# A change to a kernel

A Trainium2 kernel in raw Bass. Each change is traced through the code before it is run; then its result is given, and at the end why.

## The inputs

From the reference program:

~~~python
D_MODEL = 1024
BATCH = 1
SEQ = 256
DEPTH = 2
CHUNK = 64
EXPAND = 2
D_INNER = EXPAND * D_MODEL
POOL_WINDOWS = (2, 4, 8, 16)
N_POOL_GROUPS = len(POOL_WINDOWS)
POOL_GROUP = D_INNER // N_POOL_GROUPS
HGRN_HEAD_DIM = 128
HGRN_HEADS = D_INNER // HGRN_HEAD_DIM
N_MIXERS = 2
N_POOL_LAYERS = (DEPTH + 1) // 2
N_HGRN_LAYERS = DEPTH // 2
EPS = 1e-6
DEPTH_2 = 1
GRID_W = 64
CTX_LEN = 256
HEAD_DIM = 64
ATT_W = D_MODEL // 2
NA_HEADS = ATT_W // HEAD_DIM
NA_ROWS_MAX = 8
NA_COLS = 16
NA_QCOLS = 16
SG_W = D_MODEL // 4
SG_GROUPS = 4
SG_CHUNK = 128
CV_W = D_MODEL // 4
CV_GROUPS = 4
CV_KERNEL = 31
MIX_W = ATT_W + SG_W + CV_W
N_IN = 3 * ATT_W + 2 * SG_W + 2 * CV_W
D_FF = 256 * ((8 * D_MODEL // 3 + 255) // 256)
FFN_KERNEL = 3
NEG_INF = -1e30
_drawn_inputs = setup_inputs
def setup_inputs(seed=0):
    out = dict(first_inputs(seed))
    for name, value in second_inputs(seed + 1).items():
        if name != "x":
            out[name + "_2"] = value
    return out
def setup_inputs(seed=0):
    import zlib
    import numpy as np
    out = dict(_drawn_inputs(seed))
    spreads = {}
    factors = {'norm1_g_2': 5.311,
     'na_rpb_2': 8.0,
     'sg_norm_g_2': 8.0,
     'sg_norm_b_2': 24.314,
     'sg_b_2': 4.881,
     'cv_b_2': 64.0,
     'cv_norm_g_2': 57.764,
     'cv_norm_b_2': 180.524,
     'norm2_g_2': 3.556,
     'ffn_conv_b_2': 23.274}
    for name, (base, spread) in spreads.items():
        noise = np.random.default_rng([zlib.crc32(name.encode()), seed]).standard_normal(out[name].shape)
        drawn = base * np.exp(spread * noise) if base else spread * noise
        out[name] = __import__('jax').numpy.asarray(drawn.astype(out[name].dtype))
    for name, factor in factors.items():
        out[name] = (out[name] * factor).astype(out[name].dtype)
    return out
~~~

## The kernel

This version passes the check below. Parts that the changes do not touch are left out, as marked.

~~~python
from contextlib import ExitStack, contextmanager
import concourse.bass as bass
from concourse import mybir
P = 128
TOK = 256
D = 1024
KD = D // P
INNER = 2048
KI = INNER // P
HEADS = KI
ATT = 512
NA_HEADS = 8
DFF = 2816
KF = DFF // P
GRID = 64
TAPS = 31
SLAB = 4096
EPS = 1e-6
# ... lines 19 to 22 left out
I32 = mybir.dt.int32
# ... lines 24 to 27 left out
class Signal:
    def __init__(self, nc, stack, name):
        self.sem = stack.enter_context(nc.semaphore(name))
# ... lines 31 to 33 left out
    def on(self, instruction, k=1):
        instruction.then_inc(self.sem, k)
        self.count += k
        return (self.sem, self.offset + self.count)
# ... lines 38 to 41 left out
def _build(nc, h, out, stack):
    pe, act, dve, pool, sp = nc.tensor, nc.scalar, nc.vector, nc.gpsimd, nc.sync
    stack.enter_context(nc.allow_non_contiguous_dma(reason="short rows of parameters"))
    base = (nc.sbuf_base + 63) // 64 * 64
    top = [base]
    def at(offset, name, shape, dt=F32):
        return nc.alloc_sbuf_tensor_at(name, [P] + shape, dt, offset=offset)
# ... lines 49 to 53 left out
    def fixed(name, shape, dt=F32):
        t = at(top[0], name, shape, dt)
        top[0] += size(shape, dt)
        return t
    class Region:
        def __init__(self, nbytes):
# ... lines 60 to 62 left out
            self.next = self.start
        def restart(self, skip=0):
            self.next = self.start + skip
        def new(self, name, shape, dt=F32):
            t = at(self.next, name, shape, dt)
            self.next += size(shape, dt)
            assert self.next <= self.end, (name, self.next - self.end)
            return t
    raw = [fixed(f"raw{j}", [SLAB]) for j in range(2)]
    w_hi = [fixed(f"w_hi{j}", [SLAB], F32R) for j in range(2)]
    w_lo = [fixed(f"w_lo{j}", [SLAB], F32R) for j in range(2)]
    XT = fixed("XT", [KD, TOK])
    XH = fixed("XH", [KD, TOK], F32R)
    XL = fixed("XL", [KD, TOK], F32R)
    ident = fixed("ident", [P])
    ones = fixed("ones", [P])
    block64 = fixed("block64", [P])
    sel8 = fixed("sel8", [15])
    table = [fixed(f"table{n}", [w]) for n, w in enumerate((128, 116, 88))]
    mod = fixed("mod", [48])
    mod_ctx = fixed("mod_ctx", [16])
    silu_c = fixed("silu_c", [16])
    lb = fixed("lb", [4, KI])
    gain = fixed("gain", [4, KD])
# ... lines 87 to 92 stand in the diff
    rR = Region(nc.sbuf_usable_end - top[0])
    acc = [stack.enter_context(nc.psum_tensor(f"acc{b}", [P, 512], F32)) for b in range(4)]
    misc = [stack.enter_context(nc.psum_tensor(f"misc{b}", [P, 512], F32)) for b in range(4)]
    def sig(name):
        return Signal(nc, stack, name)
    raw_in = [sig(f"raw_in{j}") for j in range(2)]
# ... lines 99 to 102 left out
    acc_free = [sig(f"acc_free{b}") for b in range(4)]
    V, A, G, T = (sig(n) for n in ("vector_step", "scalar_step", "pool_step", "tensor_step"))
    step_of = {V: dve, A: act, G: pool, T: pe}
    chains = (V, A, G, T)
    def wait(eng, *tokens):
        for t in tokens:
            if t is not None:
                eng.wait_ge(t[0], t[1])
    def v(f, *after, **k):
        wait(dve, *after)
        return V.on(f())
    def a(f, *after):
        wait(act, *after)
        return A.on(f())
    def g(f, *after):
        wait(pool, *after)
        return G.on(f())
    def latest(chain):
        return (chain.sem, chain.offset + chain.count)
# ... lines 122 to 124 left out
        before = [c.count for c in chains]
# ... lines 126 to 135 left out
    def view(t, offset, *dims):
        whole = t[:, :] if len(t.shape) == 2 else t[:, :, :]
        return bass.AP(whole.tensor, offset, [list(whole.ap[0])] + [list(d) for d in dims])
    def load(pair, j, src, first=False):
        if not first:
            for done in (lo_done, lo_pool):
                sp.wait_ge(done.sem, 2 * pair + j + 1)
# ... lines 143 to 145 left out
        for part in parts:
            wide = part.shape[2]
            sp.dma_start(dst[:, :, c:c + wide], part).then_inc(raw_in[j].sem, 64 * wide // n)
            c += wide
    def split(pair, j, tiles_before, width=SLAB):
# ... lines 151 to 153 left out
        half, part = width // 2, width // 8 * 3
        for c in (slice(0, half), slice(half, width)):
            act.activation(w_hi[j][:, c], raw[j][:, c], ACT.Copy).then_inc(hi_done.sem, 1)
        for eng, halves_done, c, done in ((pool, 1, slice(0, part), lo_pool), (dve, 2, slice(part, width), lo_done)):
            eng.wait_ge(hi_done.sem, 4 * pair + 2 * j + halves_done)
            eng.tensor_tensor(w_lo[j][:, c], raw[j][:, c], w_hi[j][:, c].bitcast(F32),
                              ALU.subtract).then_inc(done.sem, 1)
# ... lines 161 to 163 left out
    def slab_ready(pair, j):
        for done in (lo_done, lo_pool):
            pe.wait_ge(done.sem, 2 * pair + j + 3)
    def project(q, b, w, cols, X, K):
        pe.wait_ge(acc_free[b].sem, q + 1)
# ... lines 169 to 175 left out
    def project_tokens(q, b, w, cols, width, X, K, half, at_col=0, first=True, last=True):
        if first:
            pe.wait_ge(acc_free[b].sem, q + 1)
# ... lines 179 to 189 left out
    def freed(q, b, instruction):
        instruction.then_inc(acc_free[b].sem, 1)
        return (acc_free[b].sem, q + 2)
# ... lines 193 to 212 left out
        both = (3 - j) * INNER + i * 2 * P
# ... lines 214 to 218 left out
        return w_down[:, :, bass.ds(n * P, P)]
    s_x, s_par, s_ctx, s_row, s_pad, s_bias, s_scr = (sig(n) for n in (
        "x_in", "parameters_in", "context_in", "rows_in", "padded_in", "bias_in", "scratch_out"))
    s_ada = [sig(f"ada_in{n}") for n in range(2)]
    rM.restart()
    x_tok = rM.new("x_tok", [2, D])
# ... lines 225 to 236 stand in the diff
    for n, names in enumerate((
            ("norm_g", "pool_scale", "hgrn_lower_bounds", "hgrn_norm_g", "final_g", "c_2", "c_ctx_2",
             "norm1_g_2", "norm2_g_2", "final_norm_g_2"),
            ("ada_b_2", "cv_w_2", "cv_b_2", "cv_norm_g_2", "cv_norm_b_2"),
            ("ffn_conv_w_2", "ffn_conv_b_2"))):
        r = 0
        for name in names:
            src = h[name]
            s = src.shape
# ... lines 246 to 253 stand in the diff
    def param(name, i=0, n=1):
        t, r, k = place[name]
        if isinstance(i, int):
            return table[t][:, r + i:r + i + n]
        return table[t][:, bass.ds(i + r, n)]
    one = g(lambda: pool.memset(ident[:, :], 0.0))
    ident_ok = g(lambda: pool.affine_select(out=ident[:, :], in_=ident[:, :], compare_op=ALU.not_equal, fill=1.0,
                                            base=0, pattern=[[-1, P]], channel_multiplier=1), one)
    ones_ok = v(lambda: dve.memset(ones[:, :], 1.0))
    v(lambda: dve.memset(block64[:, :], 0.0))
    z = v(lambda: dve.memset(sel8[:, :], 0.0))
# ... lines 265 to 270 stand in the diff
    pool.sem_inc(lo_pool.sem, 2)
    m1 = g(lambda: pool.memset(mask_f[:, :, :], 1.0))
    for l in range(7):
        B = 1 << l
        mk = mask_f[:, l, :].rearrange("p (n b) -> p n b", b=B)
        t1 = g(lambda: pool.affine_select(out=mk, in_=mk, compare_op=ALU.is_ge, fill=0.0, base=0,
# ... lines 277 to 284 stand in the diff
            bb = band[:, n, c0:c1]
            b2 = g(lambda: pool.affine_select(out=bb, in_=bb, compare_op=ALU.is_ge, fill=0.0, base=0,
# ... lines 287 to 315 stand in the diff
            t = T.on(m)
# ... lines 317 to 324 stand in the diff
    v(lambda: dve.tensor_tensor(lb[:, 0, :], r0, lb[:, 2, :], ALU.subtract), t)
    t = v(lambda: dve.tensor_tensor(lb[:, 1, :], r1, lb[:, 2, :], ALU.subtract))
    t = a(lambda: act.activation(lb[:, 0:2, :], lb[:, 0:2, :], ACT.Exp, bias=0.0), t)
    t = v(lambda: dve.tensor_tensor(lb[:, 2, :], lb[:, 0, :], lb[:, 1, :], ALU.add), t)
    t = v(lambda: dve.reciprocal(lb[:, 2, :], lb[:, 2, :]), t)
    v(lambda: dve.tensor_tensor(lb[:, 3, :], lb[:, 0, :], lb[:, 2, :], ALU.mult), t)
    t = v(lambda: dve.tensor_tensor(lb[:, 1, :], lb[:, 1, :], lb[:, 2, :], ALU.mult), t)
    t = v(lambda: dve.tensor_tensor(lb[:, 0, :], lb[:, 3, :], lb[:, 1, :], ALU.add), t)
# ... lines 333 to 362 stand in the diff
    sg = at(rM.start + KI * TOK * 4, "sg", [4, TOK])
    rM.restart()
    MH = rM.new("MH", [KF, TOK], F32R)
    ML = rM.new("ML", [KF, TOK], F32R)
    def ada_load(chunk, n, *after):
# ... lines 368 to 370 left out
    def ada(chunk, turn, context):
        read = []
        for n in range(2):
            dve.wait_ge(s_ada[n].sem, 16 * turn + 16)
            for kk in range(4):
                k = 4 * n + kk
                for who in range(1 + context):
                    w, o = ada_raw[n][:, kk, :], ada_acc[:, who, :]
                    s = silu_c[:, 8 * who + k:8 * who + k + 1]
                    if k == 0:
                        t = v(lambda: dve.tensor_scalar(o, w, s, None, ALU.mult), latest(T))
                        summed = [t, t]
                    else:
                        t = v(lambda: dve.scalar_tensor_tensor(out=o, in0=w, scalar=s, in1=o, op0=ALU.mult,
                                                               op1=ALU.add), summed[who])
                    summed[who] = t
            read.append(t)
        return read
    def ada_sum(context, *after):
        wait(pe, *after)
        for who in range(1 + context):
            for n in range(4):
                m = pe.matmul(misc[1][:, 4 * who + n:4 * who + n + 1], ada_acc[:, who, n * P:n * P + P],
                              ones[:, 0:1], start=True, stop=True)
        return T.on(m)
    def ada_store(chunk, context, summed):
        t = summed
        tb, r, _ = place["ada_b_2"]
        for who in range(1 + context):
            dst = (mod, mod_ctx)[who]
            d, bias = dst[:, bass.ds(chunk * 4, 4)], table[tb][:, bass.ds(chunk * 4 + r, 4)]
            t = v(lambda: dve.tensor_tensor(d, misc[1][:, 4 * who:4 * who + 4], bias, ALU.add), t)
    W8 = [weights(j, 8) for j in range(2)]
    W4 = [weights(j, 4, n=512) for j in range(2)]
    W16 = [weights(j, 16) for j in range(2)]
    W22 = [weights(j, KF, n=P) for j in range(2)]
# ... lines 407 to 413 stand in the diff
        for n, src in enumerate((pool_in(grp, 0), pool_in(grp, 1), pool_grp(grp))):
            u = 3 * e + n
            load(3 * i + u // 2, u % 2, src)
        step = [(3 * i + (3 * e + n) // 2, (e + n) % 2) for n in range(3)]
        ahead = [(3 * i + (3 * e + n + 2) // 2, (e + n) % 2) for n in range(3)]
        for b in range(2):
            ada_load(grp, b, latest(V))
        slab_ready(*step[0])
        for b in range(4):
            project_tokens(q, b, W8[step[0][1]], (b // 2) * 256, 256, X, KD, b % 2)
        read = ada(grp, turn, True)
        wait(act, latest(T))
        for b in range(4):
            complete(act, q, b)
            f = (b // 2) * 256
            freed(q, b, act.activation(v_tok[:, b % 2, f:f + 256], acc[b][:, 0:256], ACT.Copy))
# ... lines 430 to 432 left out
        for b in range(4):
            project(q + 1, b, W8[step[1][1]], b * P, X, KD)
            for f in ((0, 1), (2, 3), (), ())[b]:
                wait(pe, *((acc_free[n].sem, q + 2) for n in (2 * (f // 2), 2 * (f // 2) + 1)))
                o = misc[2 + f // 2][:, (f % 2) * TOK:(f % 2) * TOK + TOK]
                pe.matmul(o, v_tok[:, 0, f * P:f * P + P], band[:, bass.ds(grp, 1), 0:TOK],
                          start=True, stop=False)
                m = pe.matmul(o[:, P:TOK], v_tok[:, 1, f * P:f * P + P], band[:, bass.ds(grp, 1), TOK:384],
                              start=False, stop=True)
                if f % 2:
                    pools.append(T.on(m))
# ... lines 444 to 464 left out
        rounded = []
        for b in range(5):
            if b < 4:
                wait(dve, (acc_free[b].sem, q + 3))
                complete(dve, q + 2, b)
                t = freed(q + 2, b, dve.scalar_tensor_tensor(
                    out=sg[:, b, :], in0=acc[b][:, 0:TOK], scalar=param("pool_scale", 4 * grp + b, 1),
                    in1=sg[:, b, :], op0=ALU.mult, op1=ALU.mult))
                rounded.append(a(lambda: act.activation(MH[:, bass.ds(4 * grp + b, 1), :], sg[:, b, :], ACT.Copy), t))
            if b > 0:
                n = bass.ds(4 * grp + b - 1, 1)
                m_ok = v(lambda: dve.tensor_tensor(ML[:, n, :], sg[:, b - 1, :], MH[:, n, :].bitcast(F32),
                                                   ALU.subtract), rounded[b - 1])
        split(*ahead[2], 4 * q + 12)
        ada_store(8 + grp, False, summed)
    with loop(2, V=66, A=12, T=8) as i:
        pool_group(i, 0)
        pool_group(i, 1)
    m_ok = latest(V)
    pair, q = 6, 12
    def out_projection(pair, q, w, gate=None, between=None, **per):
        with loop(2, **per) as i:
            for j in range(2):
# ... lines 488 to 490 left out
                for n in range(2):
                    b = 2 * j + n
                    project(q + i, b, W16[j], n * P, (MH, ML), KI)
                    complete(dve, q + i, b)
                    x = XT[:, bass.ds(4 * i + b, 1), :]
                    freed(q + i, b, dve.tensor_tensor(x, acc[b][:, 0:TOK], x, ALU.add))
# ... lines 497 to 503 stand in the diff
            ada_load(4 + n, b, latest(V))
# ... lines 505 to 519 stand in the diff
    QK = [rM.new(f"QK{j}", [2, TOK]) for j in range(2)]
    DD = [rM.new(f"DD{j}", [2, TOK]) for j in range(2)]
    AT = [rM.new(f"AT{j}", [3, P]) for j in range(2)]
    VT = rM.new("VT", [2, 2 * P])
    sigma = rM.new("sigma", [2, TOK])
    gsig = rM.new("gsig", [2, TOK])
# ... lines 526 to 536 stand in the diff
        for n in range(2):
            pe.matmul(misc[0][:, n * P:n * P + P], kk[:, n * P:n * P + P], qq[:, n * P:n * P + P],
                      start=True, stop=True)
        col = 2 * P
        for l in range(7):
            B = 1 << l
            for n in range(2):
                bank, c = divmod(col, 512)
                lhs = kk[:, n * P:n * P + P] if l == 0 else KQ[:, 2 * l, n * P:n * P + P]
                rhs = view(KQ, (2 * l + 1) * TOK + n * P + B, (2 * B, 64 // B), (1, B))
                o = misc[bank][:, c:c + 64].rearrange("p (n b) -> p n b", b=B)
                pe.matmul(o, lhs, rhs, start=True, stop=True)
                col += 64
        bank, c = divmod(col, 512)
        return T.on(pe.matmul(misc[bank][:, c:c + P], KQ[:, 14, 0:P], KQ[:, 15, P:TOK], start=True, stop=True))
    def score_copies(j):
        md = view(mask_diag, 0, (0, 2), (1, P))
        t = v(lambda: dve.copy_predicated(AT[j][:, 0:3:2, :], md, misc[0][:, 0:2 * P].rearrange("p (n t) -> p n t", n=2)))
        col = 2 * P
        for l in range(7):
            B = 1 << l
            bank, c = divmod(col, 512)
            dims = [(2 * B, 64 // B), (1, B)]
            o = view(AT[j], B, (2 * P, 2), *dims)
            m = view(mask_level, l * 64, (0, 2), (B, 64 // B), (1, B))
            d = misc[bank][:, c:c + P].rearrange("p (n m b) -> p n m b", n=2, b=B)
# ... lines 563 to 565 left out
        bank, c = divmod(col, 512)
        return v(lambda: dve.tensor_copy(AT[j][:, 1, :], misc[bank][:, c:c + P]), t)
    def value_matmuls(j):
        o = misc[3][:, 0:TOK]
# ... lines 570 to 572 left out
    def levels(j, ready):
        for l in range(LEVELS):
            B = 1 << l
            dims = [(2 * B, P // B), (TOK + B, 2), (1, B)]
            src, dec, o = view(QK[j], 0, *dims), view(DD[j], 0, *dims), view(KQ, l * 2 * TOK, *dims)
            made = v(lambda: dve.tensor_tensor(o, src, dec, ALU.mult), ready)
            if l < LEVELS - 1:
                other = view(DD[j], TOK + 2 * B - 1, (2 * B, P // B), (-B, 2), (0, B))
                ready = v(lambda: dve.tensor_tensor(dec, dec, other, ALU.mult))
        return made
    def head(i, j, q0, pair0):
# ... lines 584 to 593 left out
        if j == 0:
            wait(pe, *((acc_free[b].sem, q + 1) for b in (2, 3)))
# ... lines 596 to 624 left out
        for b, ready in zip((2, 3), g_ok):
            wait(dve, ready)
# ... lines 627 to 635 left out
    wait(pe, latest(V), latest(A), *((acc_free[b].sem, q + 1) for b in (2, 3)))
# ... lines 637 to 641 left out
    wait(pe, t, latest(A))
# ... lines 643 to 668 left out
    for n in range(0, HEADS, 2):
        b = (n // 2) % 2
        bank = misc[1 + b]
        wait(pe, read[b])
        for k in range(2):
            m = pe.matmul(bank[:, k * TOK:k * TOK + TOK], L8[0:8, (n + k) % 8, :],
                          R8[0:8, 0, (n // 8) * TOK:(n // 8) * TOK + TOK], start=True, stop=True)
        t = T.on(m)
        both = slice(n + 2, n + 4)
        pv = bank[:, :].rearrange("p (k t) -> p k t", k=2)
        read[b] = t = v(lambda: dve.tensor_tensor(O[:, both, :], O[:, both, :], pv, ALU.mult), t)
        t = v(lambda: dve.tensor_tensor(O[:, both, :], O[:, both, :], SG[:, n:n + 2, :], ALU.mult), t)
        t = a(lambda: act.activation(MH[:, n:n + 2, :], O[:, both, :], ACT.Copy), t)
        m_ok = v(lambda: dve.tensor_tensor(ML[:, n:n + 2, :], O[:, both, :], MH[:, n:n + 2, :].bitcast(F32),
                                           ALU.subtract), t)
    wait(pe, m_ok)
    x_ok = out_projection(pair, q, w_hgrn_out)
    pair, q = pair + 2, q + 2
    rM.restart()
    MIXH = rM.new("MIXH", [8, TOK], F32R)
    MIXL = rM.new("MIXL", [8, TOK], F32R)
    HCH = rM.new("HCH", [KD, TOK], F32R)
    HCL = rM.new("HCL", [KD, TOK], F32R)
    QT = rM.new("QT", [4, TOK])
    CP = rM.new("CP", [2, TOK + TAPS - 1])
    CA = rM.new("CA", [2, TOK])
    U = rM.new("U", [2, TOK])
    rR.restart()
    BIAS = rR.new("BIAS", [2, NA_HEADS, TOK])
    KT = rR.new("KT", [4, 2 * TOK])
    VV = rR.new("VV", [4, ATT])
    VG = rR.new("VG", [2, TOK])
    SR = rR.new("SR", [2, TOK])
    BS = rM.new("BS", [2, P])
    WS = rstd[:, :, :].rearrange("p a (b q) -> p (a b) q", b=2)
    c_tok = at(rM.start, "c_tok", [2, D])
# ... lines 705 to 711 stand in the diff
    scratch = nc.dram_tensor("rpb_padded", (NA_HEADS * 15, P), F32, kind="Internal").ap()
    def cols2(n, width=512):
        return w_in2[:, :, n:n + width]
    load(pair, 0, cols2(2048))
    load(pair, 1, cols2(1536))
    for b in range(4):
        for eng in (sp, pool, act, dve, pe):
            eng.wait_ge(acc_free[b].sem, q + 1)
    sp.dma_start(c_tok[:, :, :], h["ctx_2"][0].rearrange("(a p) n -> p a n", a=2)).then_inc(s_ctx.sem, 16)
# ... lines 721 to 724 left out
    n_rows = 0
    for k, name in enumerate(("sg_norm_g_2", "sg_norm_b_2")):
        sp.dma_start(SR[:, k, :], spread(name, 0, 256, P)).then_inc(s_row.sem, 16)
        n_rows += 16
    for n in range(4):
        sp.dma_start(BS[64 * (n % 2):64 * (n % 2) + 64, n // 2, :], spread("sg_b_2", n * P, P, 64))\
          .then_inc(s_row.sem, 16)
        n_rows += 16
    sp.dma_start(ws_in[:, :, :], h["sg_w_2"][0].rearrange("g p q -> p g q")).then_inc(s_row.sem, 16)
    n_rows += 16
    sp.dma_start(rpb[0:120, :], h["na_rpb_2"].rearrange("a h r c -> (a h r) c")).then_inc(s_pad.sem, 16)
    t = g(lambda: pool.memset(pad[:, :], 0.0))
    back = view(rpb, REL - 1, (-1, REL))
    t = g(lambda: pool.tensor_copy(pad[0:120, 48:48 + REL], bass.AP(back.tensor, REL - 1, [[back.ap[0][0], 120], [-1, REL]])),
          t, (s_pad.sem, 16))
    wait(sp, t)
    sp.dma_start(scratch, pad[0:120, :]).then_inc(s_scr.sem, 16)
    sp.wait_ge(s_scr.sem, 16)
    n_bias = 0
    for r in range(4):
        for r2 in range(4):
            dst = BIAS[64 * (r % 2):64 * (r % 2) + 64, r // 2, :, (3 - r2) * GRID:(4 - r2) * GRID]
            src = bass.AP(scratch.tensor, (r2 - r + 7) * P, [[1, 64], [15 * P, NA_HEADS], [1, GRID]])
            sp.dma_start(dst, src).then_inc(s_bias.sem, 16)
            n_bias += 16
    pool.wait_ge(s_bias.sem, n_bias)
    for a0 in range(2):
        for r in range(2):
            part = BIAS[64 * r:64 * r + 64, a0, :, :].rearrange("p h (r c) -> p (h r) c", c=GRID)
            left, right = part[:, :, 16:64], part[:, :, 0:48]
            t = g(lambda: pool.affine_select(out=left, in_=left, compare_op=ALU.is_ge, fill=-1e30, base=55,
                                             pattern=[[0, 32], [-1, 48]], channel_multiplier=-1))
            bias_ok = g(lambda: pool.affine_select(out=right, in_=right, compare_op=ALU.is_ge, fill=-1e30,
# ... lines 758 to 783 stand in the diff
    cz = v(lambda: dve.memset(CP[:, :, :], 0.0), (s_scr.sem, 16))
    for f in range(2):
        complete(act, q, 2 + f)
        t = freed(q, 2 + f, act.activation(CA[:, f, :], acc[2 + f][:, 0:TOK], ACT.Sigmoid, bias=0.0))
        wait(dve, t, cz)
        complete(dve, q, f)
        gated = freed(q, f, dve.tensor_tensor(CP[:, f, 15:15 + TOK], acc[f][:, 0:TOK], CA[:, f, :], ALU.mult))
# ... lines 791 to 796 stand in the diff
                w, x = param("cv_w_2", 2 * k + f), CP[:, f, k:k + TOK]
                if k == 0:
                    chain[f] = v(lambda: dve.tensor_scalar(CA[:, f, :], x, w, param("cv_b_2", f), ALU.mult,
                                                           ALU.add), (acc_free[f].sem, q + 1), chain[f])
# ... lines 801 to 806 stand in the diff
        m = pe.transpose(misc[3][:, n * P:n * P + P], ws_in[:, n, :], ident[:, :])
    t = T.on(m)
    ws_ok = v(lambda: dve.tensor_copy(WS, misc[3][:, :].rearrange("p (g q) -> p g q", g=4)), t)
    slab_ready(pair, 1)
    for b in range(2):
        project(q, b, W8[1], b * P, X, KD)
    for b in range(2):
        project_tokens(q, 2 + b, W8[1], 256, 256, X, KD, b)
    for b in range(2):
# ... lines 816 to 821 stand in the diff
        t = freed(q, 2 + b, act.activation(VG[:, b, :], acc[2 + b][:, 0:TOK], ACT.Gelu_apprx_tanh, bias=0.0))
        t = v(lambda: dve.bn_stats(stats[:, b, 0:6], VG[:, b, :]), t)
        t = v(lambda: dve.bn_aggr(stats[:, b, 6:8], stats[:, b, 0:6]), t)
        t = v(lambda: dve.tensor_scalar(stats[:, b, 0:1], stats[:, b, 7:8], EPS, None, ALU.add), t)
        t = a(lambda: act.activation(stats[:, b, 1:2], stats[:, b, 0:1], ACT.Sqrt, bias=0.0), t)
        t = v(lambda: dve.reciprocal(stats[:, b, 2:3], stats[:, b, 1:2]), t)
        t = v(lambda: dve.tensor_scalar(VG[:, b, :], VG[:, b, :], stats[:, b, 6:7], stats[:, b, 2:3], ALU.subtract,
                                        ALU.mult), t)
        t = v(lambda: dve.tensor_tensor(VG[:, b, :], VG[:, b, :], SR[:, 0, :], ALU.mult), t)
        vg_ok = v(lambda: dve.tensor_tensor(VG[:, b, :], VG[:, b, :], SR[:, 1, :], ALU.add), t)
# ... lines 832 to 837 stand in the diff
            k_ok = freed(q + who, b, act.activation(KT[:, b, who * TOK:who * TOK + TOK], acc[b][:, 0:TOK], ACT.Copy))
        if who == 0:
            wait(pe, vg_ok, ws_ok)
            for n in range(4):
                for half in range(2):
                    c = (n // 2) * TOK + half * P
                    m = pe.matmul(misc[0][64 * (n % 2):64 * (n % 2) + 64, c:c + P],
                                  VG[:, half, n * 64:n * 64 + 64], WS[:, n, :], start=True, stop=True)
            mixed = T.on(m)
# ... lines 847 to 850 left out
    mv = misc[0][:, :].rearrange("p (f a t) -> p f a t", f=2, a=2)
    uv = U[:, :, :].rearrange("p f (a t) -> p f a t", a=2)
    bsv = view(BS, 0, (P, 2), (0, 2), (1, P))
    t = v(lambda: dve.tensor_tensor(mv, mv, bsv, ALU.add))
    t = v(lambda: dve.tensor_tensor(uv, uv, mv, ALU.mult), t)
    t = a(lambda: act.activation(MIXH[:, 4:6, :], U[:, :, :], ACT.Copy), t)
    v(lambda: dve.tensor_tensor(MIXL[:, 4:6, :], U[:, :, :], MIXH[:, 4:6, :].bitcast(F32), ALU.subtract), t)
    slab_ready(pair + 1, 1)
    for b in range(4):
        project_tokens(q, b, W8[1], 0, 512, (X, HC)[b // 2], KD, b % 2)
        complete(act, q, b)
        v_ok = freed(q, b, act.activation(VV[:, b, :], acc[b][:, :], ACT.Copy))
# ... lines 863 to 866 left out
    for b in range(4):
        project(q, b, W8[0], b * P, X, KD)
# ... lines 869 to 874 left out
    wait(pe, chain[0], chain[1], latest(V))
# ... lines 876 to 885 left out
    for f in range(2):
        t2 = v(lambda: dve.tensor_scalar(CA[:, f, :], CA[:, f, :], param("cv_norm_g_2", f), param("cv_norm_b_2", f),
# ... lines 888 to 897 left out
    scale = 0.125
# ... lines 899 to 913 left out
        S, E = SS[half], EE[half]
# ... lines 915 to 924 left out
    def turn(n, half):
# ... lines 926 to 928 left out
        for k in range(4):
            m = pe.transpose(misc[2 + half][:, k * P:k * P + P], EE[half][:, k * P:k * P + P], ident[:, :])
        e_read[half] = t = T.on(m)
        turned[n, half] = a(lambda: act.activation(
            PT[:, :, half * P:half * P + P], misc[2 + half][:, :].rearrange("p (k t) -> p k t", k=4), ACT.Copy),
            t, pv_done)
    def values(n):
        r0, b = 64 * (n % 2), n // 2
        wait(pe, turned[n, 0], turned[n, 1])
        if n % 2 == 0:
            pe.wait_ge(acc_free[b].sem, q + 1)
        for k in range(4):
            m = pe.matmul(acc[b][r0:r0 + 64, 0:TOK], VV[:, k, n * 64:n * 64 + 64], PT[:, k, :],
                          start=k == 0, stop=k == 3)
        if n % 2 == 0:
            return T.on(m)
# ... lines 945 to 948 left out
    for n in range(NA_HEADS):
        for half in range(2):
# ... lines 951 to 953 left out
        for half in range(2):
            turn(n, half)
        pv_done = values(n)
        if n % 2:
            b = n // 2
            complete(act, q, b)
            t = a(lambda: act.activation(MIXH[:, b, :], acc[b][:, 0:TOK], ACT.Copy))
            wait(dve, t)
# ... lines 962 to 967 stand in the diff
        slab_ready(pr, j)
        for b in range(4):
# ... lines 970 to 978 stand in the diff
        else:
            split(pair + 4, 0, 4 * q + 4)
# ... lines 981 to 997 stand in the diff
        before = latest(V)
        for b in range(4):
            project(q, b, W8[j], b * P, X, KD)
        for f in range(2):
            complete(act, q, f)
            wait(act, before)
            t = freed(q, f, act.activation(GP[:, f, 1:1 + TOK], acc[f][:, 0:TOK], ACT.Copy))
            k = 2 * n + f
            w = [param("ffn_conv_w_2", KF * tap + k, 1) for tap in range(3)]
            t = v(lambda: dve.tensor_scalar(GC[:, f, :], GP[:, f, 0:TOK], w[0], param("ffn_conv_b_2", k, 1),
                                            ALU.mult, ALU.add), t)
            for tap in (1, 2):
                t = v(lambda: dve.scalar_tensor_tensor(out=GC[:, f, :], in0=GP[:, f, tap:tap + TOK], scalar=w[tap],
                                                       in1=GC[:, f, :], op0=ALU.mult, op1=ALU.add), t)
            tt = a(lambda: act.activation(GC[:, f, :], GC[:, f, :], ACT.Silu, bias=0.0), t)
            wait(dve, tt)
            complete(dve, q, 2 + f)
            t = freed(q, 2 + f, dve.tensor_tensor(GC[:, f, :], GC[:, f, :], acc[2 + f][:, 0:TOK], ALU.mult))
        both = bass.ds(2 * n, 2)
        t = a(lambda: act.activation(MH[:, both, :], GC[:, :, :], ACT.Copy), t)
        t = v(lambda: dve.tensor_tensor(ML[:, both, :], GC[:, :, :], MH[:, both, :].bitcast(F32), ALU.subtract), t)
# ... lines 1019 to 1022 left out
    with loop(5, V=14, A=6) as i:
# ... lines 1024 to 1028 left out
    wait(pe, latest(V))
    pair, q = pair + 5, q + 10
    tiles = 4 * q
    def down(i, j, ahead):
# ... lines 1033 to 1035 left out
        pe.wait_ge(acc_free[j].sem, q + i + 1)
        (wh, wl) = W22[j]
        o = acc[j][:, 0:TOK]
# ... lines 1039 to 1044 left out
        x = XT[:, bass.ds(n, 1), :]
        freed(q, j, dve.scalar_tensor_tensor(out=x, in0=acc[j][:, 0:TOK], scalar=mod[:, bass.ds(40 + n, 1)],
                                             in1=x, op0=ALU.mult, op1=ALU.add))
        if ahead:
            split(pair + i + 1, j, tiles + n + 1, KF * P)
    with loop(3) as i:
        down(i, 0, True)
# ... lines 1052 to 1070 stand in the diff
        sp.dma_start(out[0, half * P:half * P + P, :], OT[:, half, :]).then_inc(s_out.sem, 16)
    sp.wait_ge(s_out.sem, 32)
_INS = ["x", "norm_g", "pool_w_in", "pool_w_grp", "pool_scale", "pool_w_out", "hgrn_w_in",
        "hgrn_lower_bounds", "hgrn_norm_g", "hgrn_w_out", "final_g", "c_2", "ctx_2", "c_ctx_2",
        "ada_w_2", "ada_b_2", "norm1_g_2", "w_in_2", "na_rpb_2", "sg_norm_g_2", "sg_norm_b_2",
        "sg_w_2", "sg_b_2", "cv_w_2", "cv_b_2", "cv_norm_g_2", "cv_norm_b_2", "w_out_2",
        "norm2_g_2", "ffn_w_up_2", "ffn_conv_w_2", "ffn_conv_b_2", "ffn_w_down_2",
        "final_norm_g_2"]
def kernel(**inputs):
# ... lines 1080 to 1089 left out
    out = nc.dram_tensor("out_0_dram", (1, TOK, D), F32, kind="ExternalOutput").ap()
# ... lines 1091 to 1093 left out
~~~

## The check

Each version is built for the chip and then run in the instruction-level simulator with its race detector on. The run must end, and the outputs must be finite and agree with the reference within bounds. A version can fail by a data race, a semaphore race, a deadlock, NaN or inf, wrong values, a read of memory that it has not written, or a refusal by the build. The simulator fills memory that was never written with NaN and refuses most reads of bytes that still belong to an earlier tile.

## Change 1, to the kernel above

~~~diff
--- before.py
+++ after.py
@@ -87,6 +87,7 @@
     mask_diag = fixed("mask_diag", [P], U8)
     mask_level = fixed("mask_level", [7, 64], U8)
     rstd = fixed("rstd", [2, TOK])
+    eps = fixed("eps", [2])
     stats = fixed("stats", [2, 8])
     soft = fixed("soft", [2, 4])
     rM = Region(2 * KF * TOK * 4)
@@ -225,12 +226,10 @@
     par = [rM.new(f"par{n}", [P]) for n in range(3)]
     rR.restart()
     band = rR.new("band", [4, 384])
-    iota_i = rM.new("iota_i", [TOK], I32)
-    iota_f = rM.new("iota_f", [TOK])
-    inverse = rM.new("inverse", [TOK])
+    iota_i = rM.new("iota_i", [16], I32)
+    first = rM.new("first", [4, 16])
     mask_f = rM.new("mask_f", [7, 64])
     SQ = rM.new("SQ", [KD, TOK])
-    XN = rM.new("XN", [KD, TOK])
     sp.dma_start(x_tok[:, :, :], h["x"][0].rearrange("(a p) n -> p a n", a=2)).then_inc(s_x.sem, 16)
     place = {}
     n_par = 0
@@ -246,8 +245,7 @@
             flat = {1: "(r c) -> r c", 2: "a (r c) -> (a r) c", 3: "a b (r c) -> (a b r) c"}[len(s)]
             src = src.rearrange(flat, c=P)
             k = src.shape[0]
-            if n_par >= 0:
-                sp.dma_start(par[n][r:r + k, :], src).then_inc(s_par.sem, 16)
+            sp.dma_start(par[n][r:r + k, :], src).then_inc(s_par.sem, 16)
             n_par += 1
             place[name] = (n, r, k)
             r += k
@@ -265,6 +263,7 @@
     v(lambda: dve.memset(block64[0:64, 0:64], 1.0), z)
     v(lambda: dve.memset(block64[64:P, 64:P], 1.0))
     sel_ok = v(lambda: dve.memset(sel8[:, 7:8], 1.0))
+    eps_ok = v(lambda: dve.memset(eps[:, :], EPS))
     for b in range(4):
         dve.sem_inc(acc_free[b].sem, 1)
     dve.sem_inc(lo_done.sem, 2)
@@ -277,8 +276,9 @@
                                           pattern=[[-2 * B, 64 // B], [0, B]], channel_multiplier=1), m1)
         mask_ok = g(lambda: pool.affine_select(out=mk, in_=mk, compare_op=ALU.is_ge, fill=0.0, base=B - 1,
                                                pattern=[[2 * B, 64 // B], [0, B]], channel_multiplier=-1), t1)
-    i1 = g(lambda: pool.iota(iota_i[:, :], pattern=[[1, TOK]], base=1, channel_multiplier=0))
-    b1 = g(lambda: pool.memset(band[:, :, :], 1.0))
+    i1 = g(lambda: pool.iota(iota_i[:, :], pattern=[[1, 16]], base=1, channel_multiplier=0))
+    for n in range(4):
+        b1 = g(lambda: pool.memset(band[:, n, :], 1.0 / (2 << n)))
     for n in range(4):
         w = 2 << n
         for half, (c0, c1) in enumerate(((0, 256), (256, 384))):
@@ -287,29 +287,38 @@
                                               pattern=[[1, c1 - c0]], channel_multiplier=-1), b1)
             b3 = g(lambda: pool.affine_select(out=bb, in_=bb, compare_op=ALU.is_ge, fill=0.0, base=w - 1,
                                               pattern=[[-1, c1 - c0]], channel_multiplier=1), b2)
-    f1 = v(lambda: dve.tensor_copy(iota_f[:, :], iota_i[:, :]), i1, b3, mask_ok)
-    v(lambda: dve.tensor_copy(mask_level[:, :, :], mask_f[:, :, :]))
-    mask2_ok = v(lambda: dve.tensor_copy(mask_diag[:, :], ident[:, :]), ident_ok)
-    for n in range(4):
-        w = 2 << n
-        f2 = v(lambda: dve.tensor_scalar(inverse[:, :], iota_f[:, :], float(w), None, ALU.min), f1)
-        f3 = v(lambda: dve.reciprocal(inverse[:, :], inverse[:, :]), f2)
-        v(lambda: dve.tensor_tensor(band[:, n, 0:256], band[:, n, 0:256], inverse[:, :], ALU.mult), f3)
-        f1 = v(lambda: dve.tensor_tensor(band[:, n, 256:384], band[:, n, 256:384], inverse[:, P:TOK], ALU.mult))
-        for c in (0, 256):
-            f1 = v(lambda: dve.tensor_tensor(band[:, n, c:c + P], band[:, n, c:c + P], ident[:, :], ALU.subtract), f1)
-    band_ok = f1
-    pe.wait_ge(s_par.sem, 16 * n_par)
-    wait(pe, ident_ok)
-    for n, wdt in enumerate((128, 116, 88)):
-        m = pe.transpose(misc[3][:, n * P:n * P + wdt], par[n][0:wdt, :], ident[0:wdt, 0:wdt])
-    par_t = T.on(m)
-    for n, wdt in enumerate((128, 116, 88)):
-        par_ok = v(lambda: dve.tensor_copy(table[n][:, :], misc[3][:, n * P:n * P + wdt]), par_t)
+    def roots(X, sq, ready, bank, *free):
+        for k in range(KD):
+            t = a(lambda: act.activation(sq[:, k, :], X[:, k, :], ACT.Square, bias=0.0), ready[k])
+            wait(pe, t, *(free if k == 0 else ()))
+            m = pe.matmul(misc[bank][:, 0:TOK], ones[:, :], sq[:, k, :], start=k == 0, stop=k == KD - 1)
+        t = T.on(m)
+        a(lambda: act.activation(eps[:, 1:2], eps[:, 0:1], ACT.Sqrt, bias=0.0), eps_ok)
+        t = a(lambda: act.activation(rstd[:, 1, :], misc[bank][:, 0:TOK], ACT.Sqrt, bias=eps[:, 0:1], scale=1.0 / D), t)
+        return v(lambda: dve.reciprocal(rstd[:, 0, :], rstd[:, 1, :]), t)
+    def normed(X, xn, gain_of, ready):
+        return [v(lambda: dve.scalar_tensor_tensor(out=xn[:, k, :], in0=X[:, k, :], scalar=gain_of(k),
+                                                   in1=rstd[:, 0, :], op0=ALU.mult, op1=ALU.mult), ready)
+                for k in range(KD)]
+    def norm_in(X, xn, hi, lo, gain_of, shift_of, ready):
+        rounded, done = [], []
+        for k in range(KD + 2):
+            if k < KD:
+                t = v(lambda: dve.scalar_tensor_tensor(out=xn[:, k, :], in0=X[:, k, :], scalar=gain_of(k),
+                                                       in1=rstd[:, 0, :], op0=ALU.mult, op1=ALU.mult), ready)
+                shift = shift_of(k) if shift_of else 0.0
+                rounded.append(a(lambda: act.activation(hi[:, k, :], xn[:, k, :], ACT.Identity, bias=shift), t))
+            if k > 1:
+                n = k - 2
+                shift = shift_of(n) if shift_of else 0.0
+                done.append(v(lambda: dve.scalar_tensor_tensor(out=lo[:, n, :], in0=xn[:, n, :], scalar=shift,
+                                                               in1=hi[:, n, :].bitcast(F32), op0=ALU.add,
+                                                               op1=ALU.subtract), rounded[n]))
+        return done
     def turn_in(src, dst, arrived, frees):
         wait(pe, arrived, *frees)
         done = []
-        for n, (half, kq) in enumerate(((0, 0), (0, 4), (1, 0), (1, 4))):
+        for n, (half, kq) in enumerate(((0, 0), (1, 0), (0, 4), (1, 4))):
             for k in range(4):
                 m = pe.transpose(misc[n][:, k * P:k * P + P],
                                  src[:, half, (kq + k) * P:(kq + k + 1) * P], ident[:, :])
@@ -317,8 +326,28 @@
             done.append(v(lambda: dve.tensor_copy(
                 dst[:, kq:kq + 4, half * P:half * P + P],
                 misc[n][:, :].rearrange("p (k t) -> p k t", k=4)), t))
-        return done[-1]
-    x_ok = turn_in(x_tok, XT, (s_x.sem, 16), (par_ok,))
+        return [done[1 + 2 * (k // 4)] for k in range(KD)]
+    x_ok = turn_in(x_tok, XT, (s_x.sem, 16), (ident_ok,))
+    t = roots(XT, SQ, x_ok, 0, x_ok[-1])
+    pe.wait_ge(s_par.sem, 16 * n_par)
+    for n, wdt in enumerate((128, 116, 88)):
+        m = pe.transpose(misc[3][:, n * P:n * P + wdt], par[n][0:wdt, :], ident[0:wdt, 0:wdt])
+    par_t = T.on(m)
+    for n, wdt in enumerate((128, 116, 88)):
+        par_ok = v(lambda: dve.tensor_copy(table[n][:, :], misc[3][:, n * P:n * P + wdt]), par_t)
+    wait(dve, par_ok)
+    wait(act, par_ok)
+    xn_ok = norm_in(XT, SQ, XH, XL, lambda k: param("norm_g", k), None, t)
+    for n in range(4):
+        f1 = v(lambda: dve.tensor_scalar(first[:, n, :], iota_i[:, :], float(2 << n), 0.5 ** (n + 1), ALU.min, ALU.mult),
+               i1)
+    f1 = v(lambda: dve.reciprocal(first[:, :, :], first[:, :, :]), f1)
+    f1 = v(lambda: dve.tensor_tensor(band[:, :, 0:16], band[:, :, 0:16], first[:, :, :], ALU.mult), f1, b3)
+    for c in (0, TOK):
+        band_ok = v(lambda: dve.tensor_tensor(band[:, :, c:c + P], band[:, :, c:c + P],
+                                              view(ident, 0, (0, 4), (1, P)), ALU.subtract), f1, ident_ok)
+    v(lambda: dve.tensor_copy(mask_level[:, :, :], mask_f[:, :, :]), mask_ok)
+    mask2_ok = v(lambda: dve.tensor_copy(mask_diag[:, :], ident[:, :]))
     r0 = param("hgrn_lower_bounds", 0, KI)
     r1 = param("hgrn_lower_bounds", KI, KI)
     t = v(lambda: dve.tensor_tensor(lb[:, 2, :], r0, r1, ALU.max), par_ok)
@@ -333,30 +362,9 @@
     t = v(lambda: dve.tensor_tensor(lb[:, 0, :], lb[:, 0, :], lb[:, 3, :], ALU.subtract), t)
     lb_ok = v(lambda: dve.tensor_scalar(lb[:, 1, :], lb[:, 0, :], -1.0, 1.0, ALU.mult, ALU.add), t)
     silu_ok = a(lambda: act.activation(silu_c[:, :], param("c_2", 0, 16), ACT.Silu, bias=0.0), par_ok)
-    def rms(X, sq, xn, ready, bank, free):
-        t = a(lambda: act.activation(sq[:, :, :], X[:, :, :], ACT.Square, bias=0.0), ready)
-        wait(pe, t, free, ones_ok)
-        for k in range(KD):
-            m = pe.matmul(misc[bank][:, 0:TOK], ones[:, :], sq[:, k, :], start=k == 0, stop=k == KD - 1)
-        t = T.on(m)
-        t = v(lambda: dve.tensor_scalar(rstd[:, 0, :], misc[bank][:, 0:TOK], 1.0 / D, EPS, ALU.mult, ALU.add), t)
-        t = a(lambda: act.activation(rstd[:, 1, :], rstd[:, 0, :], ACT.Sqrt, bias=0.0), t)
-        t = v(lambda: dve.reciprocal(rstd[:, 0, :], rstd[:, 1, :]), t)
-        r = view(rstd, 0, (0, KD), (1, TOK))
-        return v(lambda: dve.tensor_tensor(xn[:, :, :], X[:, :, :], r, ALU.mult), t)
-    def halves(src, hi, lo, k, ready, scale=None, shift=None):
-        if scale is not None:
-            if shift is None:
-                ready = v(lambda: dve.tensor_scalar(src[:, k, :], src[:, k, :], scale, None, ALU.mult), ready)
-            else:
-                ready = v(lambda: dve.tensor_scalar(src[:, k, :], src[:, k, :], scale, shift, ALU.mult, ALU.add), ready)
-        t = a(lambda: act.activation(hi[:, k, :], src[:, k, :], ACT.Copy), ready)
-        return v(lambda: dve.tensor_tensor(lo[:, k, :], src[:, k, :], hi[:, k, :].bitcast(F32), ALU.subtract), t)
-    t = rms(XT, SQ, XN, x_ok, 0, x_ok)
-    for k in range(KD):
-        xn_ok = halves(XN, XH, XL, k, t, param("norm_g", k))
     ada_raw = [rR.new(f"ada_raw{n}", [4, 512]) for n in range(2)]
     ada_acc = rR.new("ada_acc", [2, 512])
+    p_hi_at = rR.next
     p_hi = rR.new("p_hi", [4, TOK], F32R)
     p_lo = rR.new("p_lo", [4, TOK], F32R)
     v_tok = at(rM.start + (KF + KI) * TOK * 4, "v_tok", [2, 512])
@@ -407,7 +415,7 @@
     X = (XH, XL)
     split(0, 0, None)
     split(0, 1, None)
-    wait(pe, xn_ok, band_ok)
+    wait(pe, xn_ok[-1], band_ok)
     wait(dve, silu_ok)
     def pool_group(i, e):
         grp, q, turn = 2 * i + e, 6 * i + 3 * e, 4 * i + 2 * e
@@ -497,7 +505,7 @@
                 if finish:
                     finish()
                 split(pair + i + 1, j, 4 * (q + i) + 2 * j + 2)
-        return (acc_free[3].sem, q + 3)
+        return [(acc_free[k % 4].sem, q + 2 + k // 4) for k in range(KD)]
     wait(pe, m_ok)
     def late_ada(n):
         for b in range(2):
@@ -505,15 +513,10 @@
         read = ada(4 + n, 8 + n, False)
         return lambda: ada_store(4 + n, False, ada_sum(False, read[1]))
     x_ok = out_projection(pair, q, w_pool_out, between=late_ada, V=18, T=2)
-    for b in range(3):
-        wait(act, (acc_free[b].sem, q + 3))
     pair, q = pair + 2, q + 2
-    rM.restart()
-    SQ2 = rM.new("SQ2", [KD, TOK])
-    XN2 = rM.new("XN2", [KD, TOK])
-    t = rms(XT, SQ2, XN2, x_ok, 0, latest(V))
-    for k in range(KD):
-        xn_ok = halves(XN2, XH, XL, k, t, param("norm_g", KD + k))
+    SQ2 = at(p_hi_at, "SQ2", [KD, TOK])
+    t = roots(XT, SQ2, x_ok, 0, latest(V))
+    xn_ok = norm_in(XT, SQ2, XH, XL, lambda k: param("norm_g", KD + k), None, t)[-1]
     wait(pe, xn_ok)
     rM.restart()
     KQ = rM.new("KQ", [LEVELS * 2, TOK])
@@ -526,11 +529,11 @@
     rR.restart()
     O = rR.new("O", [HEADS + 2, TOK])
     SG = rR.new("SG", [HEADS, TOK])
-    zs = xn_ok
+    zs = x_ok[-1]
     for t0 in (KQ, *QK, *AT, VT):
         zs = g(lambda: pool.memset(t0[:, :, :], 0.0), zs)
     wait(pe, zs)
-    wait(act, zs, x_ok)
+    wait(act, zs)
     wait(dve, zs)
     def score_matmuls(j):
         kk, qq = QK[j][:, 0, :], QK[j][:, 1, :]
@@ -705,7 +708,6 @@
     XC = at(rM.start + 8192, "XC", [KD, TOK])
     ws_in = at(rM.start + 32768, "ws_in", [4, P])
     SQ3 = at(rR.start + 16384, "SQ3", [KD, TOK])
-    XN3 = at(rR.start + 24576, "XN3", [KD, TOK])
     pad = at(rM.start + 36864, "pad", [P])
     REL = 31
     rpb = at(rM.start + 36864 + 512, "rpb", [REL])
@@ -758,26 +760,21 @@
                                                    base=-56, pattern=[[0, 32], [1, 48]],
                                                    channel_multiplier=1), t)
     wait(pool, bias_ok)
-    t = rms(XT, SQ3, XN3, x_ok, 0, latest(V))
-    for k in range(KD):
-        x_ok = v(lambda: dve.tensor_scalar(XT[:, k, :], XN3[:, k, :], param("final_g", k), None, ALU.mult), t)
     for n, (gname, m0, s0) in enumerate((("norm1_g_2", mod, 8), ("norm1_g_2", mod_ctx, 8), ("norm2_g_2", mod, 32))):
         gain_ok = v(lambda: dve.scalar_tensor_tensor(out=gain[:, n, :], in0=m0[:, s0:s0 + 8], scalar=1.0,
                                                      in1=param(gname, 0, 8), op0=ALU.add, op1=ALU.mult))
-    t = rms(XT, SQ3, XN3, x_ok, 0, gain_ok)
-    for k in range(KD):
-        xn_ok = halves(XN3, XH, XL, k, t, gain[:, 0, k:k + 1], mod[:, k:k + 1])
-    xc_ok = turn_in(c_tok, XC, (s_ctx.sem, 16), (xn_ok,))
-    t = rms(XC, SQ3, XN3, xc_ok, 0, xc_ok)
-    for k in range(KD):
-        hc_ok = halves(XN3, HCH, HCL, k, t, gain[:, 1, k:k + 1], mod_ctx[:, k:k + 1])
+    t = roots(XT, SQ3, x_ok, 0, latest(V))
+    x_ok = normed(XT, XT, lambda k: param("final_g", k), t)
+    t = roots(XT, SQ3, x_ok, 0, x_ok[0])
+    wait(dve, gain_ok)
+    xn_ok = norm_in(XT, SQ3, XH, XL, lambda k: gain[:, 0, k:k + 1], lambda k: mod[:, k:k + 1], t)
     HC = (HCH, HCL)
     for n, (c, j) in enumerate(((512, 0), (1024, 1), (0, 0))):
         load(pair + 1 + n // 2, j, cols2(c))
     load(pair + 2, 1, w_out2[:, :, 0:512])
     load(pair + 3, 0, w_out2[:, :, 512:1024])
     load(pair + 3, 1, up_slab(0))
-    wait(pe, xn_ok, hc_ok)
+    wait(pe, xn_ok[-1])
     slab_ready(pair, 0)
     for b in range(4):
         project(q, b, W8[0], b * P, X, KD)
@@ -791,6 +788,7 @@
     split(pair + 1, 0, 4 * q + 4)
     q += 1
     chain = [gated, gated]
+    xc_ok = turn_in(c_tok, XC, (s_ctx.sem, 16), ())
     def conv(k0, k1):
         for k in range(k0, k1):
             for f in range(2):
@@ -801,6 +799,9 @@
                 else:
                     chain[f] = v(lambda: dve.scalar_tensor_tensor(out=CA[:, f, :], in0=x, scalar=w, in1=CA[:, f, :],
                                                                   op0=ALU.mult, op1=ALU.add), chain[f])
+    def context():
+        t = roots(XC, SQ3, xc_ok, 0, xc_ok[-1])
+        return norm_in(XC, SQ3, HCH, HCL, lambda k: gain[:, 1, k:k + 1], lambda k: mod_ctx[:, k:k + 1], t)[-1]
     pe.wait_ge(s_row.sem, n_rows)
     dve.wait_ge(s_row.sem, n_rows)
     for n in range(4):
@@ -816,6 +817,7 @@
         complete(act, q, b)
         u_ok = freed(q, b, act.activation(U[:, b, :], acc[b][:, 0:TOK], ACT.Gelu_apprx_tanh, bias=0.0))
     split(pair + 1, 1, 4 * q + 4)
+    hc_ok = context()
     conv(0, 8)
     for b in range(2):
         complete(act, q, 2 + b)
@@ -832,6 +834,8 @@
     q += 1
     slab_ready(pair + 1, 0)
     for who, xx in enumerate((X, HC)):
+        if who:
+            wait(pe, hc_ok)
         for b in range(4):
             project(q + who, b, W8[0], b * P, xx, KD)
             complete(act, q + who, b)
@@ -962,6 +966,7 @@
             mix_ok = freed(q, b, dve.tensor_tensor(MIXL[:, b, :], acc[b][:, 0:TOK],
                                                    MIXH[:, b, :].bitcast(F32), ALU.subtract))
     q += 1
+    x_ok = []
     wait(pe, mix_ok)
     for n in range(2):
         pr, j = pair + 2 + (n + 1) // 2, (n + 1) % 2
@@ -970,9 +975,9 @@
             project(q, b, W8[j], b * P, (MIXH, MIXL), KD)
             complete(dve, q, b)
             k = 4 * n + b
-            x_ok = freed(q, b, dve.scalar_tensor_tensor(out=XT[:, k, :], in0=acc[b][:, 0:TOK],
+            x_ok.append(freed(q, b, dve.scalar_tensor_tensor(out=XT[:, k, :], in0=acc[b][:, 0:TOK],
                                                         scalar=mod[:, 16 + k:17 + k], in1=XT[:, k, :],
-                                                        op0=ALU.mult, op1=ALU.add))
+                                                        op0=ALU.mult, op1=ALU.add)))
         if n == 0:
             split(pair + 3, 1, 4 * q + 4)
             load(pair + 4, 0, up_slab(1))
@@ -981,17 +986,15 @@
             load(pair + 4, 1, up_slab(2))
         q += 1
     SQ4 = at(rR.start, "SQ4", [KD, TOK])
-    XN4 = at(rR.start + 8192, "XN4", [KD, TOK])
     GP = at(rR.start + 16384, "GP", [2, TOK + 2])
     GC = at(rR.start + 20480, "GC", [2, TOK])
     rM.restart()
     MH = rM.new("MH_c", [KF, TOK], F32R)
     ML = rM.new("ML_c", [KF, TOK], F32R)
     gz = v(lambda: dve.memset(GP[:, :, :], 0.0))
-    t = rms(XT, SQ4, XN4, x_ok, 0, latest(V))
-    for k in range(KD):
-        xn_ok = halves(XN4, XH, XL, k, t, gain[:, 2, k:k + 1], mod[:, 24 + k:25 + k])
-    wait(pe, xn_ok)
+    t = roots(XT, SQ4, x_ok, 0, latest(V))
+    xn_ok = norm_in(XT, SQ4, XH, XL, lambda k: gain[:, 2, k:k + 1], lambda k: mod[:, 24 + k:25 + k], t)
+    wait(pe, xn_ok[-1])
     wait(act, gz)
     def up(pr, j, n, q, after=None):
         slab_ready(pr, j)
@@ -1052,19 +1055,17 @@
         down(i, 1, True)
     down(3, 0, False)
     down(3, 1, False)
-    x_ok = (acc_free[1].sem, q + 5)
-    wait(act, (acc_free[0].sem, q + 5))
+    x_ok = [(acc_free[k % 2].sem, q + 2 + k // 2) for k in range(KD)]
     OT = at(rR.start + 24576, "OT", [2, D])
-    t = rms(XT, SQ4, XN4, x_ok, 0, latest(V))
-    for k in range(KD):
-        t2 = v(lambda: dve.tensor_scalar(XN4[:, k, :], XN4[:, k, :], param("final_norm_g_2", k), None, ALU.mult), t)
-    wait(pe, t2)
+    t = roots(XT, SQ4, x_ok, 0, latest(V))
+    xn_ok = normed(XT, SQ4, lambda k: param("final_norm_g_2", k), t)
     s_out = sig("out_stored")
+    wait(pe, xn_ok[-1])
     for half in range(2):
         for kq in range(2):
             n = 2 * half + kq
             for k in range(4):
-                m = pe.transpose(misc[n][:, k * P:k * P + P], XN4[:, 4 * kq + k, half * P:half * P + P], ident[:, :])
+                m = pe.transpose(misc[n][:, k * P:k * P + P], SQ4[:, 4 * kq + k, half * P:half * P + P], ident[:, :])
             t = T.on(m)
             t = v(lambda: dve.tensor_copy(OT[:, half, kq * 512:kq * 512 + 512], misc[n][:, :]), t)
         wait(sp, t)
~~~

### Trace

1. Inventory, in diff order.
   - `eps` is a new fixed [2] buffer.
   - In rM, `iota_i` shrinks, `iota_f`, `inverse` and `XN` go, and `first` arrives.
   - The parameter DMA loses its always-true guard. `eps` gets a memset.
   - `band` starts as 1/w and is corrected only in columns 0:16.
   - `rms`/`halves` become `roots`/`normed`/`norm_in`, using misc[bank], `rstd` and `eps`.
   - `turn_in` reorders its banks and returns eight tokens. The parameter transposes (misc[3]) move behind the first `roots`.
   - `p_hi_at` is recorded and `SQ2` is placed there. `out_projection` returns eight acc_free tokens.
   - The memsets of KQ, QK, AT and VT wait on `x_ok[-1]` instead of `xn_ok`.
   - XN3 goes, and the final_g and norm1 norms work through XT/SQ3.
   - The context `turn_in` moves behind the CP gating with frees `()`. The context norm moves into `context()`, called after the `u_ok` loop. PE waits `hc_ok` at who=1.
   - `x_ok` becomes a list before the FFN. XN4 is replaced by SQ4, and the last norm writes SQ4.

2. Startup. Does PE still know `ones` is written once `ones_ok` is gone from the waits? DVE memsets `ones` before the copies of `turn_in`. The V count reached by `x_ok[-1]` therefore lies beyond that memset, and DVE is a strict FIFO. `wait(pe, t, *(free if k == 0 else ()))` closes it.

3. `turn_in` order: n=0 is (half 0, kq 0), n=1 is (1,0), n=2 is (0,4), n=3 is (1,4). The returned index is 1 for k=0..3 and 3 for k=4..7, so both halves of each k are covered. The first `roots` makes PE wait for done[3] before misc[0] is written. The same wait covers the later parameter transposes into misc[3]. This first use is sound.

4. Band arithmetic. For w=2, `first` = min(i,2)·0.5, whose reciprocal is 2/min(i,2). Times 1/2 this gives 1/min(i,2). For n=3 the factor is 0.5^4 = 1/16, and column 15 has i=16, giving 1. Columns from 16 on have min = w, so 1/w is right. Both second-half columns and c=256 keep 1/w, since tokens from 128 on are past the window. Values agree.

5. `eps` as bias: a [P,1] pointer operand in SBUF is legal for an activation, and scale 1/D is applied before the bias add, so sqrt(sum/D+EPS) results. The extra Sqrt writes only column 1, which nothing reads as a bias.

6. SQ2. From rR.start: band 6144, ada_raw 16384, ada_acc 4096, so `p_hi_at` is +26624, and p_hi with p_lo is 8192 bytes, exactly [8,256] fp32. SQ2 ends at 34816, as O (18432) plus SG (16384) does. SG overlaps SQ2, but its inputs come from projections behind `wait(pe, xn_ok)`, the last low half. The overlap is harmless.

7. The earlier zero memsets in rM: could PE still be reading MH/ML? `x_ok[-1]` is acc_free[3] at q+3, raised by the DVE add after `complete` of the last b=3 projection. MATMULs complete in program order, so every MH/ML read is over. The return list gives k=0..3 → q+2 and k=4..7 → q+3, matching two trips of 4i+b.

8. The moved context transposes. Previously `turn_in(c_tok, ...)` was followed by `rms(XC, ..., xc_ok)`, whose `wait(pe, t, free, ones_ok)` held PE until all four banks had been copied, and `wait(pe, xn_ok, hc_ok)` followed. Now the order on PE is:
   - `xc_ok = turn_in(c_tok, XC, (s_ctx.sem, 16), ())`: transposes into misc[0], misc[1], misc[2], misc[3];
   - definitions of `conv` and `context`, which emit nothing yet;
   - `pe.wait_ge(s_row.sem, n_rows)`;
   - four times `m = pe.transpose(misc[3][:, n * P:n * P + P], ws_in[:, n, :], ident[:, :])`.

   What orders DVE's n=3 `tensor_copy` out of misc[3] before these? Inside `turn_in` PE waits only once at the top. `s_row` is raised by SP's DMAs of SR, BS and ws_in, issued much earlier and unrelated to DVE. `dve.wait_ge(s_row.sem, n_rows)` holds DVE, not PE. So for n=0 PE writes misc[3] columns 0:128 while DVE may still be reading columns 0:512 of the same bank, or has not begun. DVE must copy misc[0], misc[1] and misc[2] first, while PE needs only four transposes. Every line between is printed, and none closes this. The Trainium skill's PSUM page says a TensorE write and a VectorE read of one bank and quadrant need a semaphore guard, since hardware does not arbitrate. This is a real unordered access, and it would also put sg_w data into XC.

9. `context()` and `rstd`. `WS = rstd[:, :, :].rearrange(...)` aliases all of rstd: [2,256] floats are 4×128. `ws_ok` copies the transposed sg_w there. Afterwards `hc_ok = context()` runs `roots`, where ACT writes `rstd[:, 1, :]` and DVE writes `rstd[:, 0, :]`. At who=0 the matmuls read `WS[:, n, :]` after `wait(pe, vg_ok, ws_ok)`. All four groups by then hold the context's sqrt and reciprocal rows, so the spatial mixing is wrong whatever the schedule.

   Is ACT's write at least ordered after DVE's ws copy? ACT waits on `xc_ok` tokens, older than `ws_ok`, and on T from PE. PE has waited s_row, slab (pair,1), acc_free from the gating round, and `xc_ok[-1]`, all of which precede the copy on DVE. The printed lines give no edge from `ws_ok` to that ACT write, so it appears as a second unordered pair; left-out helper lines could matter here, not in step 8.

10. Remaining places. SQ3 at rR+16384 coincides with KT. ACT's KT writes follow its waits on later V tokens in the VG work, so context's reads are over. The roots bank misc[0] at `context()` waits `xc_ok[-1]`. In-place `normed(XT, XT, ...)` follows the reciprocal, which needed every square. In the final part `x_ok` gives k=7 → acc_free[1] at q+5, as before, and k=0 → q+2, its first trip. These hold.

11. Weighing. Two faults stand: the unguarded reuse of misc[3] after the context `turn_in`, and the clobbered WS in rstd. The first comes earlier in execution and is an unordered PE write against a DVE read, which a race detector reports at once. The forecast is a data race on misc[3], with wrong values behind it.

Verdict before the run: it fails with a data race (chance of passing: 3 in 100).

### Result

The version failed with a data race.

~~~text
PsumBankConflict: PSUM bank conflict (core 0): DVE READ(misc3) and the earlier PE WRITE(misc3) both use PSUM bank 7, partitions 0-31, and nothing orders them: the earlier instruction is PE instruction #3884 and engine DVE is only synchronized with PE instructions through #3880.
Prior Instruction I-4318 :  PE Matmult out=[dt.float32@misc3_set+384:[[512, 128], [1, 128]]] in=[dt.float32@ident_58_set:[[128, 128], [1, 128]], dt.float32@ws_in_3906_set+384:[[512, 128], [1, 128]]] start_tensor_calc=True stop_tensor_calc=True is_transpose=True tile_size=(128, 128) tile_position=(0, 0)  update:S[tensor_step]++1
Current Instruction I-4312 : DVE TensorCopy wait:S[tensor_step]>=78 out=[dt.float32@XC_3905_set+1152:[[2048, 128], [256, 4], [1, 128]]] in=[dt.float32@misc3_set:[[512, 128], [1, 512]]]  update:S[vector_step]++1
~~~

## Trying a fix

Step 8 found the reported race: DVE I-4312 is the n=3 copy into `XC`, and PE I-4318 is the fourth `ws_in` transpose into misc3. PE must wait for `xc_ok[-1]`. Step 9's `WS` clobber also stands, so `ws_ok` must follow `context()`.

~~~diff
--- before.py
+++ after.py
@@ -804,9 +804,9 @@
         return norm_in(XC, SQ3, HCH, HCL, lambda k: gain[:, 1, k:k + 1], lambda k: mod_ctx[:, k:k + 1], t)[-1]
     pe.wait_ge(s_row.sem, n_rows)
+    wait(pe, xc_ok[-1])
     dve.wait_ge(s_row.sem, n_rows)
     for n in range(4):
         m = pe.transpose(misc[3][:, n * P:n * P + P], ws_in[:, n, :], ident[:, :])
-    t = T.on(m)
-    ws_ok = v(lambda: dve.tensor_copy(WS, misc[3][:, :].rearrange("p (g q) -> p g q", g=4)), t)
+    ws_t = T.on(m)
     slab_ready(pair, 1)
     for b in range(2):
@@ -819,4 +819,5 @@
     split(pair + 1, 1, 4 * q + 4)
     hc_ok = context()
+    ws_ok = v(lambda: dve.tensor_copy(WS, misc[3][:, :].rearrange("p (g q) -> p g q", g=4)), ws_t)
     conv(0, 8)
     for b in range(2):
~~~

The new wait puts every copy of the context's `turn_in` before the `ws_in` transposes. The moved copy writes `WS` after the last reader of the context's `rstd`; misc[3] stays untouched meanwhile, since `context()` uses misc[0]. No projection in between needs `ws_ok`, so no waiting cycle appears. The number of counted steps is unchanged. The remaining risk is a later fault that the early stop hid, in the attention, FFN or final norm; a pass is likelier. Chance of passing: 83 in 100.

The patched version passed the check.

The run confirms that the version passes with both edits together; neither was tested alone, and it was not run on a chip. The patch cures the race and keeps the context norm behind the U projections. It gives up the overlap of the `ws_in` transposes with DVE's four copies into `XC`; PE's later projections wait behind them too. "PE must wait for `xc_ok[-1]`" is too narrow: a later DVE token would also do, if its instruction does not itself depend on the `ws_in` transposes or on any other PE work behind that wait; a wait on `ws_ok` there would deadlock. Moving `ws_ok` is likewise one mend of several: a buffer for `WS` outside `rstd` would also end the clobber. No printed place needs another mend.

## Why change 1 failed

The deciding rule is the Trainium skill's PSUM page: TensorE and VectorE on one bank and quadrant must be semaphore-guarded, because hardware does not arbitrate. Before the change, `rms(XC, SQ3, XN3, xc_ok, 0, xc_ok)` made PE wait for the last copy. A chip is open to the same fault: a collision raises an error and can corrupt the read, and a late copy would take sg_w data into XC (not run).

The trace in hindsight. The forecast was right. Step 8 decided it, by listing the PE waits between the two uses of misc[3]. Step 9 overstates: "All four groups by then hold" contradicts its own unordered pair. `rstd[:, 0, :]`, groups 0 and 1, is always overwritten after the `ws_ok` copy; row 1 only if ACT's Sqrt write lands after it. Mixing is wrong either way, but the failing run stopped earlier. The ordering doubt there rests on left-out lines of `split` and `project`, and stays unsettled. The patched version lacks this second fault: its copy into WS follows the context norm's DVE work, whose reciprocal waited for the Sqrt. Step 6's 26624 and 34816 recount correctly, assuming that the unprinted `size` adds no padding.

To carry over. When a block that made an engine wait is moved away from a PSUM transpose helper, list every wait left on PE before the bank's next write, and check that one covers the last read of the bank by another engine. When a norm moves, also check what aliases its scratch, as `WS` does `rstd`.
